# Moving the seven-product FFN's weight-half sums from the Pool engine to the Vector engine

A Trainium2 kernel in raw Bass, reviewed for correctness before it was run.

## The reference

~~~python
import math
import jax
import jax.numpy as jnp
from jax import lax
import numpy as np
D_MODEL = 1024
BATCH = 1
SEQ = 512
DEPTH = 2
DEC_BATCH = 1
DEC_SEQ = 256
PAST_LEN = 128
GRID_W = 64
HEAD_DIM = 64
D_MIX = D_MODEL
A_HEADS = 4
A_DIM = A_HEADS * HEAD_DIM
A_LORA_W = 32
A_LORA_A = 32
A_LORA_G = 64
B_HEADS = 8
B_DIM = B_HEADS * HEAD_DIM
NA_KH_MAX = 8
NA_KW = 16
C_DIM = D_MIX - A_DIM - B_DIM
C_GROUPS = C_DIM // HEAD_DIM
HY_ORDER = 2
HY_BANDS = 16
HY_EMB = 1 + 2 * HY_BANDS
HY_FF = 64
HY_FAST_DECAY_PCT = 0.3
HY_SLOW_DECAY_PCT = 1.5
HY_TARGET = 1e-2
D_FF = 2816
NORM_EPS = 1e-5
GN_EPS = 64e-5
A_COLS = 3 * A_DIM + 2 * A_LORA_W + 2 * A_LORA_A + A_LORA_G
B_COLS = 3 * B_DIM
C_COLS = (HY_ORDER + 1) * C_DIM
N_PROJ = A_COLS + B_COLS + C_COLS
kernel_name = 'hybrid_bidir_rwkv7_natten2d_hyena_encoder'
def rms_norm(x, g):
    xf = x.astype(jnp.float32)
    y = xf * lax.rsqrt(jnp.mean(xf * xf, axis=-1, keepdims=True) + NORM_EPS)
    return (y * g.astype(jnp.float32)).astype(x.dtype)
def group_rms_norm(x, g, n_groups):
    xf = x.astype(jnp.float32)
    xg = xf.reshape(xf.shape[:-1] + (n_groups, xf.shape[-1] // n_groups))
    y = xg * lax.rsqrt(jnp.mean(xg * xg, axis=-1, keepdims=True) + NORM_EPS)
    return y.reshape(xf.shape) * g.astype(jnp.float32)
def swiglu(x, w_in, w_out):
    gate, up = jnp.split(x @ w_in, 2, axis=-1)
    return (jax.nn.silu(gate) * up) @ w_out
def shift_prev(x):
    return jnp.pad(x, ((0, 0), (1, 0), (0, 0)))[:, :-1]
def shift_next(x):
    return jnp.pad(x, ((0, 0), (0, 1), (0, 0)))[:, 1:]
def wkv7_scan(r, decay, k, v, kk, a, reverse):
    bsz, _, n_h, n = r.shape
    def step(s, inp):
        r_t, w_t, k_t, v_t, kk_t, a_t = inp
        s = (s * w_t[:, :, None, :]
             - jnp.einsum('bhij,bhj->bhi', s, kk_t)[..., None] * (kk_t * a_t)[:, :, None, :]
             + v_t[..., None] * k_t[:, :, None, :])
        return s, jnp.einsum('bhij,bhj->bhi', s, r_t)
    xs = tuple(jnp.swapaxes(t, 0, 1) for t in (r, decay, k, v, kk, a))
    s0 = jnp.zeros((bsz, n_h, n, n), jnp.float32)
    _, o = lax.scan(step, s0, xs, reverse=reverse)
    return jnp.swapaxes(o, 0, 1)
def rwkv7_direction(r, decay, k, v, kk, a, r_k, ln_g, ln_b, reverse):
    o = wkv7_scan(r, decay, k, v, kk, a, reverse)
    mu = jnp.mean(o, axis=-1, keepdims=True)
    var = jnp.mean(jnp.square(o - mu), axis=-1, keepdims=True)
    o = (o - mu) * lax.rsqrt(var + GN_EPS) * ln_g + ln_b
    return o + jnp.sum(r * k * r_k, axis=-1, keepdims=True) * v
def rwkv7_mixer(p, lp):
    bsz, t_len, _ = p.shape
    p = p.astype(jnp.float32)
    p = p + lp['rwkv_mu'] * (0.5 * (shift_prev(p) + shift_next(p)) - p)
    cuts = [A_DIM, 2 * A_DIM, 3 * A_DIM, 3 * A_DIM + 2 * A_LORA_W,
            3 * A_DIM + 2 * A_LORA_W + 2 * A_LORA_A]
    r, k, v, wd, ad, gd = jnp.split(p, cuts, axis=-1)
    wd = wd.reshape(bsz, t_len, 2, A_LORA_W)
    ad = ad.reshape(bsz, t_len, 2, A_LORA_A)
    w_log = -jax.nn.softplus(-(lp['rwkv_w0'] + jnp.einsum('btdr,drc->btdc', jnp.tanh(wd), lp['rwkv_w_up']))) - 0.5
    decay = jnp.exp(-jnp.exp(w_log))
    a = jax.nn.sigmoid(lp['rwkv_a0'] + jnp.einsum('btdr,drc->btdc', ad, lp['rwkv_a_up']))
    g = jax.nn.sigmoid(gd) @ lp['rwkv_g_up']
    def heads(t):
        return t.reshape(t.shape[:-1] + (A_HEADS, HEAD_DIM))
    kk = heads(k * lp['rwkv_k_k'])
    kk = kk / jnp.maximum(jnp.sqrt(jnp.sum(kk * kk, axis=-1, keepdims=True)), 1e-12)
    k_dir = heads(k[:, :, None, :] * (1.0 + (a - 1.0) * lp['rwkv_k_a']))
    decay, a = heads(decay), heads(a)
    r, v = heads(r), heads(v)
    ln_g = lp['rwkv_ln_g'].reshape(A_HEADS, HEAD_DIM)
    ln_b = lp['rwkv_ln_b'].reshape(A_HEADS, HEAD_DIM)
    y_fwd = rwkv7_direction(r, decay[:, :, 0], k_dir[:, :, 0], v, kk, a[:, :, 0],
                            lp['rwkv_r_k'], ln_g, ln_b, False)
    y_bwd = rwkv7_direction(r, decay[:, :, 1], k_dir[:, :, 1], v, kk, a[:, :, 1],
                            lp['rwkv_r_k'], ln_g, ln_b, True)
    return (y_fwd + y_bwd).reshape(bsz, t_len, A_DIM) * g
def neighbourhood_attention(p, rpb):
    bsz, t_len, _ = p.shape
    rows = t_len // GRID_W
    kh = min(NA_KH_MAX, rows)
    q, k, v = jnp.split(p, 3, axis=-1)
    def grid(t):
        return t.reshape(bsz, rows, GRID_W, B_HEADS, HEAD_DIM)
    q = grid(q) * (HEAD_DIM ** -0.5)
    k, v = grid(k), grid(v)
    col = jnp.arange(GRID_W)
    col_start = jnp.clip(col - NA_KW // 2, 0, GRID_W - NA_KW)
    col_ok = (col[None, :] >= col_start[:, None]) & (col[None, :] < col_start[:, None] + NA_KW)
    dx_idx = jnp.clip(col[None, :] - col[:, None] + NA_KW - 1, 0, 2 * NA_KW - 2)
    def row_block(r):
        rs = jnp.clip(r - kh // 2, 0, rows - kh)
        kb = lax.dynamic_slice_in_dim(k, rs, kh, axis=1)
        vb = lax.dynamic_slice_in_dim(v, rs, kh, axis=1)
        qr = lax.dynamic_index_in_dim(q, r, axis=1, keepdims=False)
        dy_idx = rs + jnp.arange(kh) - r + NA_KH_MAX - 1
        bias = rpb[:, dy_idx[None, :, None], dx_idx[:, None, :]].astype(jnp.float32)
        s = jnp.einsum('bqhd,bkwhd->bhqkw', qr, kb).astype(jnp.float32) + bias
        s = jnp.where(col_ok[:, None, :], s, -jnp.inf)
        pr = jax.nn.softmax(s.reshape(bsz, B_HEADS, GRID_W, kh * GRID_W), axis=-1)
        pr = pr.reshape(s.shape).astype(vb.dtype)
        return jnp.einsum('bhqkw,bkwhd->bqhd', pr, vb)
    o = lax.map(row_block, jnp.arange(rows))
    return jnp.moveaxis(o, 0, 1).reshape(bsz, t_len, B_DIM)
def hyena_filters(seq_len, lp):
    f32 = jnp.float32
    t = jnp.linspace(0.0, 1.0, seq_len, dtype=f32)[:, None]
    w = 2.0 * math.pi * jnp.arange(seq_len, dtype=f32)[:, None] / seq_len
    f = jnp.linspace(1e-4, HY_BANDS - 1, HY_BANDS, dtype=f32)[None, :]
    z = jnp.concatenate([t, jnp.cos(f * w), -jnp.sin(f * w)], axis=-1)
    freq = lp['hy_sin_freq'].astype(f32)
    h = jnp.sin(freq * (z @ lp['hy_ff_w1'].astype(f32) + lp['hy_ff_b1'].astype(f32)))
    h = jnp.sin(freq * (h @ lp['hy_ff_w2'].astype(f32) + lp['hy_ff_b2'].astype(f32)))
    h = (h @ lp['hy_ff_w3'].astype(f32)).reshape(seq_len, 2, HY_ORDER, C_DIM)
    max_decay = math.log(HY_TARGET) / HY_FAST_DECAY_PCT
    min_decay = math.log(HY_TARGET) / HY_SLOW_DECAY_PCT
    deltas = jnp.linspace(min_decay, max_decay, C_DIM, dtype=f32)
    h = h * jnp.exp(-t * jnp.abs(deltas))[:, None, None, :]
    h_fwd, h_bwd = h[:, 0], h[:, 1]
    kern = jnp.concatenate([h_fwd, jnp.zeros((1, HY_ORDER, C_DIM), f32), jnp.flip(h_bwd[1:], axis=0)], axis=0)
    return kern / jnp.sum(jnp.abs(kern), axis=0, keepdims=True)
def fft_long_conv(u, kern_fft, seq_len):
    u_fft = jnp.fft.rfft(u, n=2 * seq_len, axis=1)
    return jnp.fft.irfft(u_fft * kern_fft[None], n=2 * seq_len, axis=1)[:, :seq_len]
def hyena_mixer(p, lp):
    seq_len = p.shape[1]
    cw = lp['hy_conv_w']
    p = shift_prev(p) * cw[0] + p * cw[1] + shift_next(p) * cw[2] + lp['hy_conv_b']
    v, x1, x2 = jnp.split(p.astype(jnp.float32), HY_ORDER + 1, axis=-1)
    kern_fft = jnp.fft.rfft(hyena_filters(seq_len, lp), axis=0)
    d_skip = lp['hy_bias'].astype(jnp.float32)
    z = x1 * (fft_long_conv(v, kern_fft[:, 0], seq_len) + v * d_skip[0])
    return x2 * (fft_long_conv(z, kern_fft[:, 1], seq_len) + z * d_skip[1])
def encoder_layer(x, lp):
    x = x + 0.5 * swiglu(rms_norm(x, lp['norm_ffn1']), lp['ffn1_w_in'], lp['ffn1_w_out'])
    h = rms_norm(x, lp['norm_mix'])
    proj = h @ lp['w_in']
    pa, pb, pc = jnp.split(proj, [A_COLS, A_COLS + B_COLS], axis=-1)
    ya = rwkv7_mixer(pa, lp)
    yb = group_rms_norm(neighbourhood_attention(pb, lp['na_rpb']), lp['na_out_norm'], B_HEADS)
    yc = group_rms_norm(hyena_mixer(pc, lp), lp['hy_out_norm'], C_GROUPS)
    mixed = jnp.concatenate([ya, yb, yc], axis=-1).astype(x.dtype)
    x = x + mixed @ lp['w_out']
    x = x + 0.5 * swiglu(rms_norm(x, lp['norm_ffn2']), lp['ffn2_w_in'], lp['ffn2_w_out'])
    return x
def encoder_trunk(x, params, final_norm):
    for layer in range(DEPTH):
        lp = {name: arr[layer] for name, arr in params.items()}
        x = encoder_layer(x, lp)
    return rms_norm(x, final_norm)
def setup_inputs(seed: int = 0) -> dict:
    key = jax.random.key(seed)
    ks = iter(jax.random.split(key, 40))
    f32 = jnp.float32
    L = DEPTH
    def normal(shape, scale):
        return jax.random.normal(next(ks), shape, f32) * scale
    def uniform(shape, lo, hi):
        return jax.random.uniform(next(ks), shape, f32, lo, hi)
    def gain(shape):
        return 1.0 + 0.05 * jax.random.normal(next(ks), shape, f32)
    return {
        'x_prompt': normal((BATCH, SEQ, D_MODEL), 1.0),
        'x_sample': normal((DEC_BATCH, DEC_SEQ, D_MODEL), 1.0),
        'norm_ffn1': gain((L, D_MODEL)),
        'ffn1_w_in': normal((L, D_MODEL, 2 * D_FF), D_MODEL ** -0.5),
        'ffn1_w_out': normal((L, D_FF, D_MODEL), D_FF ** -0.5),
        'norm_mix': gain((L, D_MODEL)),
        'w_in': normal((L, D_MODEL, N_PROJ), D_MODEL ** -0.5),
        'rwkv_mu': uniform((L, A_COLS), 0.0, 1.0),
        'rwkv_w0': uniform((L, 2, A_DIM), -5.0, -0.5),
        'rwkv_w_up': normal((L, 2, A_LORA_W, A_DIM), 0.5 * A_LORA_W ** -0.5),
        'rwkv_a0': normal((L, 2, A_DIM), 0.5),
        'rwkv_a_up': normal((L, 2, A_LORA_A, A_DIM), 0.5 * A_LORA_A ** -0.5),
        'rwkv_g_up': normal((L, A_LORA_G, A_DIM), A_LORA_G ** -0.5),
        'rwkv_k_k': 0.85 + normal((L, A_DIM), 0.05),
        'rwkv_k_a': 1.0 + normal((L, A_DIM), 0.05),
        'rwkv_r_k': normal((L, A_HEADS, HEAD_DIM), 0.1),
        'rwkv_ln_g': gain((L, A_DIM)),
        'rwkv_ln_b': normal((L, A_DIM), 0.02),
        'na_rpb': normal((L, B_HEADS, 2 * NA_KH_MAX - 1, 2 * NA_KW - 1), 0.1),
        'na_out_norm': gain((L, B_DIM)),
        'hy_conv_w': normal((L, 3, C_COLS), 3 ** -0.5),
        'hy_conv_b': normal((L, C_COLS), 0.02),
        'hy_ff_w1': normal((L, HY_EMB, HY_FF), HY_EMB ** -0.5),
        'hy_ff_b1': normal((L, HY_FF), 0.5),
        'hy_ff_w2': normal((L, HY_FF, HY_FF), HY_FF ** -0.5),
        'hy_ff_b2': normal((L, HY_FF), 0.5),
        'hy_ff_w3': normal((L, HY_FF, 2 * HY_ORDER * C_DIM), HY_FF ** -0.5),
        'hy_sin_freq': gain((L, HY_FF)),
        'hy_bias': normal((L, HY_ORDER, C_DIM), 0.1),
        'hy_out_norm': gain((L, C_DIM)),
        'w_out': normal((L, D_MIX, D_MODEL), D_MIX ** -0.5),
        'norm_ffn2': gain((L, D_MODEL)),
        'ffn2_w_in': normal((L, D_MODEL, 2 * D_FF), D_MODEL ** -0.5),
        'ffn2_w_out': normal((L, D_FF, D_MODEL), D_FF ** -0.5),
        'final_norm': gain((D_MODEL,)),
    }
def reference(x_prompt, x_sample, norm_ffn1, ffn1_w_in, ffn1_w_out, norm_mix, w_in,
              rwkv_mu, rwkv_w0, rwkv_w_up, rwkv_a0, rwkv_a_up, rwkv_g_up, rwkv_k_k, rwkv_k_a,
              rwkv_r_k, rwkv_ln_g, rwkv_ln_b, na_rpb, na_out_norm, hy_conv_w, hy_conv_b,
              hy_ff_w1, hy_ff_b1, hy_ff_w2, hy_ff_b2, hy_ff_w3, hy_sin_freq, hy_bias, hy_out_norm,
              w_out, norm_ffn2, ffn2_w_in, ffn2_w_out, final_norm):
    params = {
        'norm_ffn1': norm_ffn1, 'ffn1_w_in': ffn1_w_in, 'ffn1_w_out': ffn1_w_out,
        'norm_mix': norm_mix, 'w_in': w_in,
        'rwkv_mu': rwkv_mu, 'rwkv_w0': rwkv_w0, 'rwkv_w_up': rwkv_w_up, 'rwkv_a0': rwkv_a0,
        'rwkv_a_up': rwkv_a_up, 'rwkv_g_up': rwkv_g_up, 'rwkv_k_k': rwkv_k_k, 'rwkv_k_a': rwkv_k_a,
        'rwkv_r_k': rwkv_r_k, 'rwkv_ln_g': rwkv_ln_g, 'rwkv_ln_b': rwkv_ln_b,
        'na_rpb': na_rpb, 'na_out_norm': na_out_norm,
        'hy_conv_w': hy_conv_w, 'hy_conv_b': hy_conv_b, 'hy_ff_w1': hy_ff_w1, 'hy_ff_b1': hy_ff_b1,
        'hy_ff_w2': hy_ff_w2, 'hy_ff_b2': hy_ff_b2, 'hy_ff_w3': hy_ff_w3, 'hy_sin_freq': hy_sin_freq,
        'hy_bias': hy_bias, 'hy_out_norm': hy_out_norm,
        'w_out': w_out, 'norm_ffn2': norm_ffn2, 'ffn2_w_in': ffn2_w_in, 'ffn2_w_out': ffn2_w_out,
    }
    y_prompt = encoder_trunk(x_prompt, params, final_norm)
    y_sample = encoder_trunk(x_sample, params, final_norm)
    return (y_prompt, y_sample)
_drawn_inputs = setup_inputs
def setup_inputs(seed=0):
    import zlib
    import numpy as np
    out = dict(_drawn_inputs(seed))
    spreads = {}
    factors = {'rwkv_w_up': 4.124,
     'rwkv_k_k': 3.459,
     'rwkv_ln_g': 2.741,
     'rwkv_ln_b': 3.666,
     'hy_out_norm': 2.742,
     'norm_ffn2': 3.052}
    for name, (base, spread) in spreads.items():
        noise = np.random.default_rng([zlib.crc32(name.encode()), seed]).standard_normal(out[name].shape)
        drawn = base * np.exp(spread * noise) if base else spread * noise
        out[name] = jnp.asarray(drawn.astype(out[name].dtype))
    for name, factor in factors.items():
        out[name] = (out[name] * factor).astype(out[name].dtype)
    return out
~~~

## The kernel before

This version passed the check below.

Parts that the change does not touch are left out, as marked.

~~~python
from contextlib import ExitStack
import numpy as np
import concourse.bass as bass
from concourse import mybir
F32 = mybir.dt.float32
F32R = mybir.dt.float32r
BF16 = mybir.dt.bfloat16
ACT = mybir.ActivationFunctionType
ALU = mybir.AluOpType
AX = mybir.AxisListType
P = 128
LAYERS = 2
D = 1024
KT = D // P
SEQ, DEC = 512, 256
T = SEQ + DEC
SEGS = [(0, SEQ), (SEQ, DEC)]
HALF = T // 2
FF = 2816
FT = FF // P
HD = 64
GRID = 64
A_DIM, B_DIM, C_DIM = 256, 512, 256
A_TILES, C_TILES, QK_TILES, V_TILES = 8, 6, 8, 4
PROJ_TILES = A_TILES + C_TILES + QK_TILES + V_TILES
OUT_TILES = D // P
FF_BLOCKS = [[(0, 6), (6, 6), (12, 5), (17, 5)], [(0, 5), (5, 5), (10, 4), (14, 4), (18, 4)]]
FF_MOST = [max(n for _, n in b) for b in FF_BLOCKS]
FF_OUTS = [2 * OUT_TILES * len(b) for b in FF_BLOCKS]
FF_USES = [2 * FT + len(b) * OUT_TILES for b in FF_BLOCKS]
RAWS, SPLITS = 3, 4
UNITS = 7
HALVES = 2 * SPLITS
KH = KT // 2
M_ORDER = (0, 4, 1, 5, 2, 6, 3, 7)
USES = FF_USES[0] + PROJ_TILES + OUT_TILES + FF_USES[1]
UNIT_BASE, OUT_SLOT = [], []
# ... lines 38 to 42 left out
CH = 64
CHUNKS = T // CH
HB = CHUNKS // 2
GROUPS = CHUNKS // 4
TILES = ((0, 0), (1, 1), (0, 1), (1, 0))
NORM_EPS, GN_EPS = 1e-5, 64e-5
DECAY_SCALE = -float(np.exp(-0.5))
TWO_PI_HI = 6.28125
TWO_PI_LO = float(2 * np.pi - 6.28125)
MAGIC = float(1.5 * 2 ** 23)
PI = 3.1415925
NEG = -1e30
PAIRS, QUADS = 4, 12
KEYS = 256
KEY_BASE = [0, 64, 192, 256, 512, 512]
V_OF = [(0, 1), (4, 5), (5, 6), (2, 3)]
V_COLUMN = [0, 16, 32, 48, 8, 24, 40]
TAIL_ITEMS = [("chain", s) for s in range(2, 8)] + [(n, i, f) for n in ("read", "mean", "var") for i in range(2) for f in range(2)]
TAIL_DONE = len(TAIL_ITEMS) // 2
TURN_ORDER = (4, 5, 0, 1, 2, 3)
INVERSE_ORDER = (4, 5, 0, 1, 2, 3)
EARLY_SPECTRA = ((0, 0), (1, 0))
K_ORDER = (0, 2, 3, 1, 4, 5, 6, 7)
EARLY_UNITS = 4
QUAD_OF = [(hp, 4) for hp in range(PAIRS)] + [(hp, g) for hp in range(PAIRS) for g in (0, 2)]
PCOLS = [("norm_ffn1", 8), ("norm_mix", 8), ("norm_ffn2", 8), ("rwkv_mu", 8), ("rwkv_w0", 4), ("rwkv_a0", 4),
# ... lines 69 to 71 left out
POFF = {}
NPAR = 0
# ... lines 74 to 76 left out
SCOLS = [("lora", 256), ("g_up", 256)]
SOFF = {}
NSMALL = 0
# ... lines 80 to 82 left out
CCOLS = [("ident", 128), ("ones", 128), ("blk", 128), ("masks", 512), ("eye", 64)]
COFF = {}
NCONST = 0
# ... lines 86 to 88 left out
LOW_D, LOW_O, UP_D, UP_O, LOW_S, UP_S, LOW_I, UP_I = range(8)
HCOLS = [("forward", 2560), ("inverse", 2560), ("decay", 1536), ("z", 768)]
HWOFF = {"w1": 0, "w2": 64, "w3": 128, "skip": 128}
NHW = 1152
SKIP_ROW = 64
FOLDS = [(0, (0, 1), (2, 3)), (0, (0, 1), (2, 3)), (1, (4,), (5,))]
FOLD_ORDER = (2, 0, 1)
TAP_TILES = [(0, 1, 2, 3), (4, 5)]
SEG_FOLDS = [(0, 1), (2,)]
TAP_GROUPS = [(0, 0), (1, 0), (0, 1), (1, 1)]
KERNEL_STORES = [(o, a) for o, s in TAP_GROUPS for a in SEG_FOLDS[s]]
FILTER_AT = {2: ("mlp", 1), 5: ("mlp", 2), 7: ("taps", 0, 0, 0), 8: ("taps", 0, 0, 2), 9: ("sum", 0, 0),
# ... lines 101 to 103 left out
FILTER_LAST_IN = [("nrm", 0, 0), ("kern", 1, 1), ("kern", 0, 2), ("kern", 1, 2)]
# ... lines 105 to 107 left out
HOFF = {}
NHY = 0
# ... lines 110 to 122 left out
def build(nc, xT, wa, par_d, small_d, const_d, hy_d, hw_d, bias_d, outT):
    v_rows = nc.dram_tensor("v_rows", (LAYERS, T, B_DIM), F32).ap()
    cqk = nc.dram_tensor("conv_q_k", (LAYERS, C_TILES + QK_TILES, P, T), F32).ap()
    kern_d = nc.dram_tensor("kern_rows", (LAYERS, 2, 3, P, 1024), F32).ap()
    with ExitStack() as ctx:
        def sem(name):
            return ctx.enter_context(nc.semaphore(name))
        ctx.enter_context(nc.sbuf_tensor("fence", [P, 212000], mybir.dt.uint8))
# ... lines 131 to 138 left out
        LIMIT = 229368
        TILE = 4 * T
# ... lines 141 to 151 left out
        Z = fix.at
        Z_SPLIT = Z + 2 * KT * TILE
        Z_MIXED = Z_SPLIT + 2 * SPLITS * 4 * KT * P
        Z_AFTER = Z_MIXED + OUT_TILES * TILE
# ... lines 156 to 227 left out
        STAGES = 3
# ... lines 229 to 240 left out
        NR = rb("NR", [P, CHUNKS, 3, CH])
        Q = rb("Q", [P, CHUNKS, 2, CH])
        M2X = rb("M2X", [P, CHUNKS, 2, CH])
        sq_a = rb("sq_a", [P, CHUNKS, CH])
        DEAD = rb.at
        LATE = DEAD
# ... lines 247 to 252 left out
        ALPHA, RHO, EYE, BETA = range(4)
# ... lines 254 to 256 left out
        SCB, BIASES = 3, 3
# ... lines 258 to 276 left out
        KERN_AT = [(8192, 12288, 26624), (0, 4096, 16384)]
# ... lines 278 to 283 left out
        ps = ctx.enter_context(nc.psum_tensor("ps", [P, 8, 512], F32))
# ... lines 285 to 315 left out
        L = range(LAYERS)
        DI = [(d, i) for d in range(2) for i in range(2)]
        BATCH = 11
        LORA_AT = {0: 0, 1: 1, 2: 2, 3: 3}
        PREPARE_AT = {(4, 1): "decay", (5, 0): "scan", (5, 1): "cum", (5, 2): "rate", (6, 0): "key", (6, 1): "ksum", (6, 2): "keys",
                      (7, 0): "alpha", (7, 2): "feat_ab", (8, 0): "rho", (8, 2): "feat"}
        CHAIN_AT = {0: 2, 1: 3, 2: 4, 3: 5, 4: 6, 6: 7}
        TAIL_AT = {(2, 8): ("read", 0, 0), (2, 9): ("read", 0, 1), (3, 0): ("mean", 0, 0), (3, 1): ("mean", 0, 1),
                   (3, 2): ("var", 0, 0), (3, 3): ("var", 0, 1), (3, 4): ("bonus", 0), (3, 5): ("bonus", 1),
                   (3, 6): ("gate", 0), (3, 8): ("gate", 1)}
        def layer_keys(fn):
            return [(l,) + k for l in L for k in fn()]
# ... lines 328 to 343 left out
        ACT_STAGES = (3, 4, 5, 7, 8, 10)
        VECTOR_STAGES = (0, 1, 2, 3, 4, 5, 6, 7, 9, 10)
        def k_ra():
# ... lines 347 to 349 left out
            for q in range(4):
                for s in range(BATCH):
# ... lines 352 to 364 left out
                    if q == 3 and s in (6, 8):
                        out += [("gate", (s - 6) // 2)]
            out += [("osq", 1, 0), ("osq", 1, 1), ("oln", 1, 0, 0), ("oln", 1, 0, 1), ("oroot", 1, 0)]
            return out + [("oln", 1, 1, 0), ("oln", 1, 1, 1), ("oroot", 1, 1)]
# ... lines 369 to 531 left out
        def whole(n):
            return n - 2 * FT * (n // USES) - sum(in_pair(USES * (n // USES) + u) for u in range(USES - FF_USES[1], n % USES))
        def slot_of(n):
            l, t = n // USES, ffn_of(n)
# ... lines 536 to 543 left out
        def tile_used(n):
            l, t = n // USES, ffn_of(n)
            if t is not None:
                if t[2] == "in":
                    return s_gu, l * 2 * FT + 2 * t[3] + 2
                return s_fo, x_count(l, t[0]) + 16 * t[1] + 2 * t[3] + 2
            u = n % USES - FF_USES[0]
# ... lines 551 to 558 left out
        def slot_free(n):
            l, t = n // USES, ffn_of(n)
            if t is not None and t[0] == 1 and t[3] < 4:
                j0, nj = FF_BLOCKS[1][t[1]]
                last = max(u for u in range(UNITS * nj) if (UNIT_BASE[t[1]] + u) % HALVES // 2 == slot_of(n))
                return s_prod, UNITS * (FT * l + j0) + last + 1
            return tile_used(n - SPLITS)
        def unit_place(j, i):
            b = [n for n, (j0, nj) in enumerate(FF_BLOCKS[1]) if j0 <= j < j0 + nj][0]
            u = UNITS * (j - FF_BLOCKS[1][b][0]) + i
            return b, u, (UNIT_BASE[b] + u) % HALVES
        def unit_tile(w, j, i):
            half = unit_place(j, i)[2]
            return w[:, half // 2, KH * (half % 2):KH * (half % 2) + KH, :]
        def unit_free(l, j, i):
            b, u, _ = unit_place(j, i)
            if u >= HALVES:
                return s_prod, UNITS * (FT * l + j) + i - HALVES + 1
            return s_fo, (x_count(l, 1) + 16 * (b - 1) if b else x_count(l, 2)) + 2 * (4 + u // 2) + 2
        def pair_use(l, j):
            b = unit_place(j, 0)[0]
            return use_base(l, 3) + 2 * j + OUT_TILES * b
        SUM_AT = {1: 0, 2: 0, 4: 1, 5: 0}
        SUM_DONE = {1: 1, 4: 2, 2: 3, 5: 4}
        def unit_raw(l, j, i):
            if i in SUM_AT:
                return wsum[:, SUM_AT[i], :, :]
            n = pair_use(l, j) + (i == 6)
            k = 0 if i == 0 else KH
            return wring[:, n % RAWS, k:k + KH, :]
        def pair_part(i, n):
            for n0, n1, tiles in parts[i]:
                if n0 <= n < n1:
                    return tiles + (n - n0,)
        def released(n):
            if in_pair(n):
                l = n // USES
                j, side = ffn_of(n)[3:]
                return s_ulo, UNITS * (FT * l + j) + (7 if side else 5)
            return s_w, whole(n) + 1
        block = ctx.enter_context(nc.Block())
        @block.sync
        def _(sp):
            def load_tile(n):
                if n >= RAWS:
                    sp.wait_ge(*released(n - RAWS))
                k = tile_k(n) * P
                sp.dma_start(wring[:, n % RAWS, :, :].rearrange("p k m -> p (k m)")[:, 0:k],
                             wa[n // USES, n % USES][:, 0:k]).then_inc(s_wa[n % RAWS], 16)
            def load_params(l):
                sp.dma_start(par[:, :], par_d[l]).then_inc(s_par, 16)
# ... lines 610 to 619 left out
            for l in L:
# ... lines 621 to 626 left out
                for n in range(C_TILES + QK_TILES):
# ... lines 628 to 632 left out
                    load_tile(USES * l + FF_USES[0] + A_TILES + 5 + n)
                for u in range(FF_USES[0] + A_TILES + 5 + C_TILES + QK_TILES, FF_USES[0] + PROJ_TILES + RAWS):
                    load_tile(USES * l + u)
                for tt in range(6):
# ... lines 637 to 680 left out
                for i, done in enumerate([("dft", 1, FOLD_ORDER[-1]), ("inv", 1, 1)]):
                    sp.wait_ge(*hp.at(l, *done))
                    sp.dma_start(x[:, 4 * i:4 * i + 4, :], outT[:, 4 * i:4 * i + 4, :]).then_inc(s_back[i], 16)
                for u in range(FF_USES[0] + PROJ_TILES + RAWS, USES):
                    if l + 1 < LAYERS and u == USES - FF_USES[1] // 2:
                        sp.wait_ge(s_g, 20 * (l + 1))
                        load_params(l + 1)
                    load_tile(USES * l + u)
            for c in range(KT):
                sp.wait_ge(s_fin, c + 1)
                sp.dma_start(outT[:, c, :], hout[:, c, :]).then_inc(s_out, 16)
            sp.wait_ge(s_out, 16 * KT)
        @block.gpsimd
        def _(pool):
            def load_decay(s):
                g = TAP_TILES[s]
                pool.dma_start(dec[:, 0:len(g), :].rearrange("p g c -> p (g c)"),
                               hy_d[:, HOFF["decay"] + 256 * g[0]:HOFF["decay"] + 256 * g[0] + 256 * len(g)]).then_inc(s_dec, 16)
            def load_table(a):
                n, i0 = (4, 4 * a) if a < 2 else (2, 8)
                forward_d = hy_d[:, HOFF["forward"]:HOFF["forward"] + 2560].rearrange("p (t i c) -> p t i c", t=2, c=P)
                pool.dma_start(tables[a % 2][:, :, 0:n, :], forward_d[:, :, i0:i0 + n, :]).then_inc(s_tab[a % 2], 16)
            def filter_taps(l, n):
                o, s = TAP_GROUPS[n]
                for p in TAP_TILES[s]:
                    pool.wait_ge(*fa.at(l, "abs", o, p))
                    if p == TAP_TILES[s][0]:
                        if n:
                            po, ps_ = TAP_GROUPS[n - 1]
                            pool.wait_ge(*fv.at(l, "scaled", po, SEG_FOLDS[ps_][-1]))
                        m = pool.tensor_copy(acc[:, :], taps[:, p % 2, :])
                    else:
                        pool.wait_ge(*fg.at(l, "acc", o, p - 1))
                        m = pool.tensor_tensor(acc[:, :], acc[:, :], taps[:, p % 2, :], ALU.add)
                    m.then_inc(*fg.inc(l, "acc", o, p))
                if s == 0:
                    pool.wait_ge(*fg.at(l, "acc", o, 3))
                    load_table(1)
            def store_kernel(l, n):
                o, s = TAP_GROUPS[n]
                for a in SEG_FOLDS[s]:
                    pool.wait_ge(*fv.at(l, "scaled", o, a))
                    pool.dma_start(kern_d[l, o, a], kst[:, :, :].rearrange("p k c -> p (k c)")).then_inc(s_kst, 16)
            def weight_sums(l, j):
                J, n = FT * l + j, pair_use(l, j)
                for t in (n, n + 1):
                    pool.wait_ge(s_wa[t % RAWS], 16 * (t // RAWS + 1))
                g1, g2 = [wring[:, n % RAWS, k:k + KH, :] for k in (0, KH)]
                u1, u2 = [wring[:, (n + 1) % RAWS, k:k + KH, :] for k in (0, KH)]
                if J:
                    pool.wait_ge(s_ulo, UNITS * (J - 1) + 6)
                pool.tensor_tensor(wsum[:, 0, :, :], u1, u2, ALU.add).then_inc(s_wsum, 1)
                pool.tensor_tensor(wsum[:, 1, :, :], g1, u1, ALU.subtract).then_inc(s_wsum, 1)
                pool.wait_ge(s_ulo, UNITS * J + 2)
                pool.tensor_tensor(wsum[:, 0, :, :], wsum[:, 0, :, :], g1, ALU.subtract).then_inc(s_wsum, 1)
                pool.wait_ge(s_wsum, 4 * J + 3)
                pool.wait_ge(s_ulo, UNITS * J + 3)
                pool.tensor_tensor(wsum[:, 0, :, :], g2, wsum[:, 0, :, :], ALU.subtract).then_inc(s_wsum, 1)
            for l in L:
                pool.wait_ge(s_gu, 2 * l * FT + 1)
                pool.dma_start(w12[0:64, :], hw_d[l, 0:64, 0:HWOFF["w3"]]).then_inc(s_hz, 16)
                pool.dma_start(hwt[0:SKIP_ROW + 1, :], hw_d[l, 0:SKIP_ROW + 1, HWOFF["w3"]:NHW]).then_inc(s_hz, 16)
                pool.dma_start(hz[0:33, :], hy_d[0:33, HOFF["z"]:HOFF["z"] + T]).then_inc(s_hz, 16)
                load_decay(0)
                load_table(0)
                for n in range(len(TAP_GROUPS)):
                    filter_taps(l, n)
                    store_kernel(l, n)
                    if n == 1:
                        pool.wait_ge(*fv.at(l, "eo", 1, 3))
                        load_decay(1)
                        pool.wait_ge(*fp.at(l, "kern", 1, 0))
                        load_table(2)
                pool.wait_ge(s_const, 16)
                pool.wait_ge(s_spill, 16 * (l + 1))
                pool.wait_ge(s_h, 8 * (2 * l + 2))
                pool.wait_ge(s_sq, 8 * (3 * l + 2))
                for t in feat:
                    m = pool.tensor_copy(t[:, :, EYE, :], eye_b(CHUNKS))
                m.then_inc(s_clear, 1)
                for j in range(FT):
                    weight_sums(l, j)
        @block.tensor
        def _(pe):
            pe_last = [None]
            norms = [0]
            gns = [0]
            def mm(out, lhsT, rhs, start=True, stop=True):
                return pe.matmul(out, lhsT, rhs, start=start, stop=stop)
            def mm3(out, lhs, rhs, start, stop):
                mm(out, lhs[0], rhs[0], start, False)
                mm(out, lhs[0], rhs[1], False, False)
                return mm(out, lhs[1], rhs[0], False, stop)
            def norm():
                pe.wait_ge(s_const, 16)
                pe.wait_ge(s_acc, 7 * (norms[0] + 1))
                for f in range(2):
                    mm(bank(6 + f, HALF), cs("ones"), rstd[:, f * HALF:(f + 1) * HALF]).then_inc(s_sum, 1)
                norms[0] += 1
            def tile_in(n):
                pe.wait_ge(s_w, whole(n) + 1)
                return wh[:, slot_of(n), :, :], wl[:, slot_of(n), :, :]
            def w_k(w, c):
                return w[0][:, c, :], w[1][:, c, :]
            def h_k(c, cols):
                return hh[:, c, cols], hl[:, c, cols]
            def filters(l, unit, block):
                job = FILTER_AT.get(unit)
                if job is None:
                    return
                if block:
                    pe.wait_ge(s_xup, x_count(l, 0) + 16 * block)
                if job[0] == "mlp":
                    n = job[1]
                    if n == 1:
                        pe.wait_ge(s_hz, 48 * (l + 1))
                    else:
                        pe.wait_ge(*fa.at(l, "sin", 1))
                    for s, (t0, tn) in enumerate(SEGS):
                        if n == 1:
                            m = mm(ps[0:64, 4 + s, 0:tn], w12[0:33, 0:64], hz[0:33, t0:t0 + tn])
# ... lines 802 to 849 left out
            def ffn(l):
                n = use_base(l, 0)
                u0 = l * 2 * FT
                hbase = KT * hmade[0]
                hmade[0] += 1
# ... lines 855 to 895 left out
            def product(l, j, i):
                J = FT * l + j
                b = 3 * (j % 2) + (0, 2, 0, 1, 0, 2, 0)[i]
                pe.wait_ge(s_ulo, UNITS * J + i + 1)
                high, low = unit_tile(wh, j, i), unit_tile(wl, j, i)
                for k in range(KH):
                    if j == 0:
                        pe.wait_ge(s_g, 20 * l + 5 * k + (1, 2, 3, 4, 5, 4, 5)[i])
                    gh, gl, _, at = pair_part(k, i)
                    m = mm3_onto(bank(b, HALF), (high[:, k, :], low[:, k, :]), (gh[:, at, :], gl[:, at, :]),
                            k == 0 and i in (0, 1, 3), k == KH - 1, i in (2, 4, 5, 6))
                m.then_inc(s_prod, 1)
            def ffn_pairs(l):
                n = use_base(l, 3)
                for b, (j0, nj) in enumerate(FF_BLOCKS[1]):
                    for j in range(j0, j0 + nj):
                        J = FT * l + j
# ... lines 913 to 934 left out
                    for m_ in range(OUT_TILES):
                        w = tile_in(n)
                        n += 1
                        for hf_ in (1, 0):
# ... lines 939 to 944 left out
                            for k in range(nj):
                                if m_ == 0:
                                    pe.wait_ge(s_act1, 2 * (FT * l + j0 + k) + 2 - hf_)
                                m = mm3(bank(4 + v % 4, HALF), w_k(w, k), (ah1[:, k, cols], al1[:, k, cols]),
                                        k == 0, k == nj - 1)
# ... lines 950 to 1098 left out
            def between(l, q, s):
# ... lines 1100 to 1127 left out
                if q == 3 and s in (6, 8):
# ... lines 1129 to 1131 left out
                    else:
                        pe.wait_ge(*ra_.at(l, "gate", 0))
                    lo = SOFF["g_up"] + P * i
                    for f, (t0, tn) in enumerate(SEGS):
                        m = mm(bank(6 + f, tn), small[0:64, lo:lo + P], pa[0:64, 7, t0:t0 + tn])
                    m.then_inc(*rp.inc(l, "gate", i))
            def prepare(l, i):
                pe.wait_ge(*rv.at(l, "ksq", i))
# ... lines 1140 to 1396 left out
        def _(sa):
            A = sa.activation
# ... lines 1399 to 1413 left out
            def split_to(n):
                while split[0] <= min(n, LAYERS * USES - 1):
                    t = split[0]
                    sa.wait_ge(s_wa[t % RAWS], 16 * (t // RAWS + 1))
                    if t >= SPLITS:
                        sa.wait_ge(*slot_free(t))
                    k = tile_k(t)
                    sa.copy(wh[:, slot_of(t), 0:k, :], wring[:, t % RAWS, 0:k, :]).then_inc(s_whi, 1)
                    split[0] += 1
            def square(m, ready, tile=None):
# ... lines 1424 to 1480 left out
            def unit_high(l, j, i):
                if i in SUM_AT:
                    sa.wait_ge(s_wsum, 4 * (FT * l + j) + SUM_DONE[i])
                else:
                    n = pair_use(l, j) + (i == 6)
                    sa.wait_ge(s_wa[n % RAWS], 16 * (n // RAWS + 1))
                sa.wait_ge(*unit_free(l, j, i))
                sa.copy(unit_tile(wh, j, i), unit_raw(l, j, i)).then_inc(s_uhi, 1)
            def hold(l, j, i):
                J = FT * l + j
                sa.wait_ge(s_prod, UNITS * J + i + 1)
                if J:
                    sa.wait_ge(s_exit, 4 * (J - 1) + (1, 2, 3)[i])
                sa.copy(held[i][:, :], bank(3 * (j % 2) + (0, 2, 0)[i], HALF)).then_inc(s_held, 1)
            def act_high1(l, j, t):
                b, _, _ = unit_place(j, 0)
                j0 = FF_BLOCKS[1][b][0]
                sa.wait_ge(s_mul1, 2 * (FT * l + j) + 2 - t)
                if b and j == j0 and t:
                    sa.wait_ge(s_fo, x_count(l, 1) + 16 * b)
                sa.copy(ah1[:, j - j0, t * HALF:(t + 1) * HALF], gated1[:, t, :]).then_inc(s_ahi1, 1)
            def silu_of(l, j, t):
                sa.wait_ge(s_exit, 4 * (FT * l + j) + (3 if t else 1))
                A(silu1[:, t, :], silu1[:, t, :], ACT.Silu).then_inc(s_sil1, 1)
            def ffn_pairs(l):
# ... lines 1506 to 1562 left out
            def pair_second(l, i, ready):
                sa.wait_ge(s_xup, ready)
                gh, _, _, at = pair_part(i, 3)
                A(gh[:, at:at + 3:2, :], x[:, KH + i, :].rearrange("p (a t) -> p a t", a=2), ACT.Copy,
                  scale=prm("norm_ffn2", KH + i)).then_inc(s_ghi, 1)
                for n, made in ((2, 2), (4, 3), (6, 4)):
                    gh, _, ts, at = pair_part(i, n)
                    sa.wait_ge(s_t, 4 * (4 * l + i) + made)
                    sa.copy(gh[:, at, :], ts[:, at, :]).then_inc(s_ghi, 1)
                square(2 * i + 1, 0, KH + i)
            def pair_done(l, p):
                ready = x_count(l, 2) + 2 * p + 2
# ... lines 1575 to 1642 left out
            def rwkv(l):
                for q in range(4):
                    for s in range(BATCH):
# ... lines 1646 to 1656 left out
                        if q == 3 and s in (6, 8):
                            i = (s - 6) // 2
                            sa.wait_ge(*rp.at(l, "gate", i))
                            for f, (t0, tn) in enumerate(SEGS):
                                m = sa.copy(pa[:, i, t0:t0 + tn], bank(6 + f, tn))
                            m.then_inc(*ra_.inc(l, "gate", i))
            def gn(tile):
                n = gns[0]
# ... lines 1665 to 1814 left out
        def _(ve):
# ... lines 1816 to 1818 left out
            TT, TS, STT = ve.tensor_tensor, ve.tensor_scalar, ve.scalar_tensor_tensor
            M, AD, SU = ALU.mult, ALU.add, ALU.subtract
# ... lines 1821 to 1828 left out
            def split_to(n):
                while split[0] <= min(n, LAYERS * USES - 1):
                    t = split[0]
                    ve.wait_ge(s_whi, whole(t) + 1)
                    k = tile_k(t)
                    TT(wl[:, slot_of(t), 0:k, :], wring[:, t % RAWS, 0:k, :], wh[:, slot_of(t), 0:k, :].bitcast(F32), SU)\
                        .then_inc(s_w, 1)
                    split[0] += 1
# ... lines 1837 to 1843 left out
            def low_h(gain, c):
                n = KT * hmade[0] + c
                ve.wait_ge(s_hhi, n + 1)
                STT(hl[:, c, :], x[:, c, :], prm(gain, c), hh[:, c, :].bitcast(F32), M, SU).then_inc(s_h, 1)
                if c == KT - 1:
                    hmade[0] += 1
# ... lines 1850 to 1873 left out
            def filters(l, unit):
# ... lines 1875 to 1891 left out
                if job and job[0] == "taps":
# ... lines 1893 to 1895 left out
                    for p in (p0, p0 + 1):
# ... lines 1897 to 1911 left out
                        TT(se[:, p - g0, :], tf, tb, AD)
                        TT(so[:, p - g0, :], tf, tb, SU).then_inc(*fv.inc(l, "eo", o, p))
                if job and job[0] == "sum":
                    _, o, s = job
# ... lines 1916 to 1920 left out
                if job and job[0] == "kern":
                    _, o, a = job
                    k = KERNEL_STORES.index((o, a))
                    ve.wait_ge(*fa.at(l, "odd", o, a))
                    ve.wait_ge(*fv.at(l, "nrm", o, FOLDS[a][0]))
                    if 6 * l + k:
                        ve.wait_ge(s_kst, 16 * (6 * l + k))
                    TT(kst[:, 0:2, :].rearrange("p t c -> p (t c)"), bank(4), kodd[:, :], AD)
                    TT(kst[:, 2:4, :].rearrange("p t c -> p (t c)"), bank(4), kodd[:, :], SU).then_inc(*fv.inc(l, "kern", o, a))
                    ve.wait_ge(*fv.at(l, "kern", o, a))
                    TT(kst[:, :, :], kst[:, :, :], nrm[:, :].unsqueeze(1).broadcast_to([P, 4, 256]), M)\
                        .then_inc(*fv.inc(l, "scaled", o, a))
            def ffn(l, cap):
                n = use_base(l, 0)
                for b, (j0, nj) in enumerate(FF_BLOCKS[0]):
                    for j in range(j0, j0 + nj):
                        split_to(min(n + 3, cap))
                        n += 2
                        for hf_ in range(2):
                            u = l * 2 * FT + 2 * j + hf_
                            cols = slice(hf_ * HALF, (hf_ + 1) * HALF)
                            ve.wait_ge(s_gu, u + 1)
                            if u >= 2:
                                ve.wait_ge(s_act, u - 1)
                            TT(silu[:, u % 2, :], bank(2 * (u % 2), HALF), rstd[:, cols], M).then_inc(s_gate, 1)
                            TT(gated[:, u % 2, :], bank(2 * (u % 2) + 1, HALF), rstd[:, cols], M).then_inc(s_up, 1)
                            ve.wait_ge(s_silu, u + 1)
                            ve.wait_ge(s_up, u + 1)
                            TT(gated[:, u % 2, :], silu[:, u % 2, :], gated[:, u % 2, :], M).then_inc(s_mul, 1)
                            ve.wait_ge(s_ahi, u + 1)
                            TT(al_[:, j - j0, cols], gated[:, u % 2, :], ah[:, j - j0, cols].bitcast(F32), SU)\
                                .then_inc(s_act, 1)
                            filters(l, 2 * j + hf_)
                    last = b == len(FF_BLOCKS[0]) - 1
                    for m in range(OUT_TILES):
                        split_to(min(n + 2, cap))
                        n += 1
                        for hf_ in range(2):
                            add_out(l, 0, 16 * b + 2 * m + hf_, 0.5, 4)
                        if last and m:
                            x_done("norm_mix", m - 1)
                x_done("norm_mix", OUT_TILES - 1)
            def unit_low(l, j, i):
                J = FT * l + j
                ve.wait_ge(s_uhi, UNITS * J + i + 1)
                if i == 4:
                    ve.wait_ge(s_wsum, 4 * J + 4)
                TT(unit_tile(wl, j, i), unit_raw(l, j, i), unit_tile(wh, j, i).bitcast(F32), SU).then_inc(s_ulo, 1)
            def first_gate(l, j):
                J, b = FT * l + j, 3 * (j % 2) + 1
                ve.wait_ge(s_prod, UNITS * J + 4)
                ve.wait_ge(s_held, 3 * J + 1)
                step(TT(bank(b, HALF), bank(b, HALF), held[0][:, :], AD))
                TT(silu1[:, 0, :], bank(b, HALF), rstd[:, 0:HALF], M).then_inc(s_exit, 1)
            def second_up(l, j):
                J, b = FT * l + j, 3 * (j % 2)
                ve.wait_ge(s_prod, UNITS * J + 5)
                ve.wait_ge(s_held, 3 * J + 2)
                TT(gated1[:, 1, :], bank(b, HALF), held[1][:, :], AD).then_inc(s_exit, 1)
                ve.wait_ge(s_exit, 4 * J + 2)
                TT(gated1[:, 1, :], gated1[:, 1, :], rstd[:, HALF:T], M)
            def second_gate(l, j):
                J, b = FT * l + j, 3 * (j % 2) + 2
                ve.wait_ge(s_prod, UNITS * J + 6)
                ve.wait_ge(s_held, 3 * J + 3)
                step(TT(bank(b, HALF), bank(b, HALF), held[2][:, :], AD))
                TT(silu1[:, 1, :], bank(b, HALF), rstd[:, HALF:T], M).then_inc(s_exit, 1)
            def first_up(l, j):
                J, b = FT * l + j, 3 * (j % 2)
                ve.wait_ge(s_prod, UNITS * J + 7)
                step_on(TT(gated1[:, 0, :], bank(b, HALF), rstd[:, 0:HALF], M), s_exit, 4 * J + 4)
            def gate_up(l, j, t):
                J = FT * l + j
                ve.wait_ge(s_sil1, 2 * J + t + 1)
                TT(gated1[:, t, :], silu1[:, t, :], gated1[:, t, :], M).then_inc(s_mul1, 1)
            def act_low1(l, j, t):
                J, j0 = FT * l + j, FF_BLOCKS[1][unit_place(j, 0)[0]][0]
                cols = slice(t * HALF, (t + 1) * HALF)
                ve.wait_ge(s_ahi1, 2 * J + 2 - t)
                TT(al1[:, j - j0, cols], gated1[:, t, :], ah1[:, j - j0, cols].bitcast(F32), SU).then_inc(s_act1, 1)
            def ffn_pairs(l):
                n = use_base(l, 3)
                after = "norm_ffn1" if l + 1 < LAYERS else None
                for b, (j0, nj) in enumerate(FF_BLOCKS[1]):
                    n += 2 * nj
                    split[0] = n
                    last = b == len(FF_BLOCKS[1]) - 1
                    cap = LAYERS * USES - 1 if last else n + OUT_TILES - 1
# ... lines 2009 to 2055 left out
            def pair_first(l, i):
                _, gl, ts, at = pair_part(i, 1)
                gain, g0 = prm("norm_ffn2", i), 4 * l + i
                ve.wait_ge(s_y, g0 + 1)
                STT(ts[:, at, :], x[:, i, HALF:T], gain, y1[:, :], M, SU).then_inc(s_t, 1)
                gh, gl0, _, at0 = pair_part(i, 0)
                ve.wait_ge(s_ghi, 6 * g0 + 1)
                STT(gl0[:, at0, :], x[:, i, 0:HALF], gain, gh[:, at0, :].bitcast(F32), M, SU).then_inc(s_g, 1)
                add_squares(2 * i)
            def pair_second(l, i):
                gain, g0 = prm("norm_ffn2", KH + i), 4 * l + i
                _, _, t1, a1 = pair_part(i, 1)
                _, _, t2, a2 = pair_part(i, 2)
                _, _, t3, a3 = pair_part(i, 4)
                _, _, t4, a4 = pair_part(i, 6)
                ve.wait_ge(s_t, 4 * g0 + 1)
                STT(t2[:, a2, :], x[:, KH + i, HALF:T], gain, t1[:, a1, :], M, SU).then_inc(s_t, 1)
                ve.wait_ge(s_t, 4 * g0 + 2)
                TT(t3[:, a3, :], t2[:, a2, :], y1[:, :], SU).then_inc(s_t, 1)
                STT(t4[:, a4, :], x[:, KH + i, 0:HALF], gain, t2[:, a2, :], M, SU).then_inc(s_t, 1)
                def low(n, highs):
                    gh, gl, ts, at = pair_part(i, n)
                    ve.wait_ge(s_ghi, 6 * g0 + highs)
                    return TT(gl[:, at, :], ts[:, at, :], gh[:, at, :].bitcast(F32), SU)
                low(1, 2).then_inc(s_g, 1)
                ve.wait_ge(s_t, 4 * g0 + 4)
                low(2, 4).then_inc(s_g, 1)
                gh, gl, _, at = pair_part(i, 3)
                STT(gl[:, at:at + 3:2, :], x[:, KH + i, :].rearrange("p (a t) -> p a t", a=2), gain,
                    gh[:, at:at + 3:2, :].bitcast(F32), M, SU).then_inc(s_g, 1)
                low(4, 5)
                low(6, 6).then_inc(s_g, 1)
# ... lines 2088 to 2141 left out
            def batch(l, q, s, g):
# ... lines 2143 to 2146 left out
                X = M2X[:, h, 1, :]
# ... lines 2148 to 2187 left out
            def prepare(l, q, part):
# ... lines 2189 to 2198 left out
                elif part == "cum":
                    TT(tmp[:, 0, :], tmp[:, 2, :], tmp[:, 0, :], SU).then_inc(*rv.inc(l, "cum", q))
                elif part == "rate":
                    step(TS(kf, tmp[:, 1, :], prm("rwkv_k_a", i), dpar[:, 16 + i:17 + i], M, AD))
# ... lines 2203 to 2270 left out
            def ocen(l, d, i, *banks):
                ve.wait_ge(*rp.at(l, "mean", d, i))
                ve.wait_ge(*rv.at(l, "oread", d, i))
                for f in range(2):
                    m = TT(half_cols(olocal[d], i, f), half_cols(olocal[d], i, f), units(banks[f]), SU)
                m.then_inc(*rv.inc(l, "ocen", d, i))
            def onorm(l, d, i):
# ... lines 2278 to 2321 left out
            def tail_item(l, n):
# ... lines 2323 to 2332 left out
                if kind == "mean":
                    ve.wait_ge(*rp.at(l, "mean", 1, i, f))
                    ve.wait_ge(*rv.at(l, "oread", 1, i, f))
                    TT(o, o, units(7), SU).then_inc(*rv.inc(l, "ocen", 1, i, f))
            def tail_end(l, i):
                ve.wait_ge(*rv.at(l, "onorm", 1, i))
                step(STT(mixed[:, i, :], flat(olocal[1][:, i, :, :]), prm("rwkv_ln_g", i), mixed[:, i, :], M, AD))
                ve.wait_ge(*ra_.at(l, "gate", i))
                TT(mixed[:, i, :], mixed[:, i, :], pa[:, i, :], M).then_inc(*rv.inc(l, "done", i))
            def gn(tile, gain, c):
# ... lines 2343 to 2349 left out
            def hyena(l):
                ve.wait_ge(s_kl, 96 * (l + 1))
                for o in range(2):
                    for j, a in enumerate(FOLD_ORDER):
                        b = 2 * (j % 2)
                        ve.wait_ge(*ha.at(l, "odd", o, a))
                        TT(xab[:, 0, :], bank(b), odd[:, j % 2, :], AD)
                        TT(xab[:, 1, :], bank(b), odd[:, j % 2, :], SU).then_inc(*hv.inc(l, "take", o, a))
                        if o and j == 2:
                            split_to(use_base(l, 2))
# ... lines 2360 to 2375 left out
                        TT(sums[:, a, 0, :], yab[:, 0, :], yab[:, 1, :], AD)
                        TT(sums[:, a, 1, :], yab[:, 0, :], yab[:, 1, :], SU).then_inc(*hq.inc(l, "sums", o, a))
                    if o == 0:
                        tail_end(l, 0)
# ... lines 2380 to 2401 left out
            def low_mixed(l, place):
                k = K_ORDER[place]
                ve.wait_ge(s_mhi, 8 * l + place + 1)
                TT(ml[:, k, :], mixed[:, k, :], mh[:, k, :].bitcast(F32), SU).then_inc(s_m, 1)
            def attention(l):
                def smooth(k):
# ... lines 2408 to 2623 left out
def kernel(**inputs):
# ... lines 2625 to 2628 left out
    args = [nc.dram_tensor(n, v.shape, mybir.dt.from_np(v.dtype), kind="ExternalInput").ap() for n, v in arrays.items()]
    args.append(nc.dram_tensor("outT", (P, KT, T), F32, kind="ExternalOutput").ap())
# ... lines 2631 to 2635 left out
~~~

## The change

The second feed-forward forms each gate/up pair from seven products whose stationary operands include sums and differences of weight halves. This change takes those four sums per pair off Pool and puts them on Vector, next to the low-part splits that already read them. The first two sums are made just before unit 0's low part. The shared buffer `wsum[:, 0]` is advanced right after the low parts of units 1 and 2, so Vector's program order and the existing `s_uhi` waits replace Pool's waits on `s_ulo`.

~~~diff
--- before.py
+++ after.py
@@ -720,23 +720,8 @@
                 o, s = TAP_GROUPS[n]
                 for a in SEG_FOLDS[s]:
                     pool.wait_ge(*fv.at(l, "scaled", o, a))
                     pool.dma_start(kern_d[l, o, a], kst[:, :, :].rearrange("p k c -> p (k c)")).then_inc(s_kst, 16)
-            def weight_sums(l, j):
-                J, n = FT * l + j, pair_use(l, j)
-                for t in (n, n + 1):
-                    pool.wait_ge(s_wa[t % RAWS], 16 * (t // RAWS + 1))
-                g1, g2 = [wring[:, n % RAWS, k:k + KH, :] for k in (0, KH)]
-                u1, u2 = [wring[:, (n + 1) % RAWS, k:k + KH, :] for k in (0, KH)]
-                if J:
-                    pool.wait_ge(s_ulo, UNITS * (J - 1) + 6)
-                pool.tensor_tensor(wsum[:, 0, :, :], u1, u2, ALU.add).then_inc(s_wsum, 1)
-                pool.tensor_tensor(wsum[:, 1, :, :], g1, u1, ALU.subtract).then_inc(s_wsum, 1)
-                pool.wait_ge(s_ulo, UNITS * J + 2)
-                pool.tensor_tensor(wsum[:, 0, :, :], wsum[:, 0, :, :], g1, ALU.subtract).then_inc(s_wsum, 1)
-                pool.wait_ge(s_wsum, 4 * J + 3)
-                pool.wait_ge(s_ulo, UNITS * J + 3)
-                pool.tensor_tensor(wsum[:, 0, :, :], g2, wsum[:, 0, :, :], ALU.subtract).then_inc(s_wsum, 1)
             for l in L:
                 pool.wait_ge(s_gu, 2 * l * FT + 1)
                 pool.dma_start(w12[0:64, :], hw_d[l, 0:64, 0:HWOFF["w3"]]).then_inc(s_hz, 16)
                 pool.dma_start(hwt[0:SKIP_ROW + 1, :], hw_d[l, 0:SKIP_ROW + 1, HWOFF["w3"]:NHW]).then_inc(s_hz, 16)
@@ -757,10 +742,8 @@
                 pool.wait_ge(s_sq, 8 * (3 * l + 2))
                 for t in feat:
                     m = pool.tensor_copy(t[:, :, EYE, :], eye_b(CHUNKS))
                 m.then_inc(s_clear, 1)
-                for j in range(FT):
-                    weight_sums(l, j)
         @block.tensor
         def _(pe):
             pe_last = [None]
             norms = [0]
@@ -1959,14 +1942,30 @@
                             add_out(l, 0, 16 * b + 2 * m + hf_, 0.5, 4)
                         if last and m:
                             x_done("norm_mix", m - 1)
                 x_done("norm_mix", OUT_TILES - 1)
+            def weight_sums(l, j):
+                J, n = FT * l + j, pair_use(l, j)
+                for t in (n, n + 1):
+                    ve.wait_ge(s_wa[t % RAWS], 16 * (t // RAWS + 1))
+                g1, u1, u2 = wring[:, n % RAWS, 0:KH, :], wring[:, (n + 1) % RAWS, 0:KH, :], wring[:, (n + 1) % RAWS, KH:KT, :]
+                TT(wsum[:, 0, :, :], u1, u2, AD).then_inc(s_wsum, 1)
+                TT(wsum[:, 1, :, :], g1, u1, SU).then_inc(s_wsum, 1)
+            def next_sum(l, j, k):
+                J, n = FT * l + j, pair_use(l, j)
+                gate = wring[:, n % RAWS, KH * k:KH * k + KH, :]
+                ve.wait_ge(s_wsum, 4 * J + (1, 3)[k])
+                TT(wsum[:, 0, :, :], *((gate, wsum[:, 0, :, :]) if k else (wsum[:, 0, :, :], gate)), SU).then_inc(s_wsum, 1)
             def unit_low(l, j, i):
                 J = FT * l + j
+                if i == 0:
+                    weight_sums(l, j)
                 ve.wait_ge(s_uhi, UNITS * J + i + 1)
                 if i == 4:
                     ve.wait_ge(s_wsum, 4 * J + 4)
                 TT(unit_tile(wl, j, i), unit_raw(l, j, i), unit_tile(wh, j, i).bitcast(F32), SU).then_inc(s_ulo, 1)
+                if i in (1, 2):
+                    next_sum(l, j, i - 1)
             def first_gate(l, j):
                 J, b = FT * l + j, 3 * (j % 2) + 1
                 ve.wait_ge(s_prod, UNITS * J + 4)
                 ve.wait_ge(s_held, 3 * J + 1)
~~~

## The check

The check is the build for the chip, then a run in the instruction-level simulator with its race detector on. The run must end, and the outputs must be finite and agree with the reference within bounds. The ways it can end:

A. it passes
B. a data race: two accesses to the same memory (SBUF, PSUM or DRAM) that nothing orders, a PSUM bank conflict among them
C. a semaphore race: a wait that different increments can meet, or an increment or clear that is not ordered with a wait and can change what the wait sees
D. deadlock or hang: instructions wait on each other for ever, whether the build finds the cycle, the simulator stops, or the run times out
E. NaN or inf turns up in an output or on the way
F. wrong values: finite, but they differ from the reference by more than the check allows
G. a read of memory that was never written or still holds another tile's data, or an access out of bounds
H. the build refuses the kernel: no space, an operand or instruction that the hardware rules do not allow, or a check of the builder such as low-precision accumulation
I. the chip stops the program with an error

## The review, before the run

**Arithmetic.** The old Pool chain made `wsum0 = u1+u2`, `wsum1 = g1-u1`, `wsum0 -= g1`, `wsum0 = g2-wsum0`. In `next_sum`, k=0 expands to `(wsum0, gate)` with gate columns `0:KH`, which is wsum0−g1. For k=1 it expands to `(gate, wsum0)` with `KH:KT`, which is g2−wsum0. Operands and order are unchanged, and so are the [128, 4, 128] shapes. The names `TT`, `AD`, `SU` and `pair_use` are in scope.

**Counts on `s_wsum`.** Each pair adds 2 in `unit_low(…,0)`, 1 after unit 1 and 1 after unit 2, so 4 per J. ACT's `SUM_DONE = {1: 1, 4: 2, 2: 3, 5: 4}` still names the right increments. All of them now come from one engine in order, so no wait can be met by a different increment.

**Read after write on Vector.** The Trainium skill's VectorE page warns that same-engine order does not protect this.
- `next_sum` waits 4J+1 or 4J+3 on its own writes.
- `unit_low` for units 1, 2 and 5 waits `s_uhi`. ACT raised that only after `sa.wait_ge(s_wsum, 4 * (FT * l + j) + SUM_DONE[i])`.
- Unit 4 has an explicit wait for 4J+4.

**Overwriting `wsum0` against ACT.**
- Unit 1's ACT read ends before `s_uhi` 7J+2, which `unit_low(…,1)` waits for. `next_sum(…,0)` follows it.
- Unit 2 works the same way with 7J+3.
- For the next pair, `unit_low(J-1,5)` waited 7(J−1)+6, and `unit_low(J-1,4)` covers `wsum1`. Vector order then places `weight_sums` later, so dropping Pool's `s_ulo` wait is sound.

**Overwriting `wsum0` against Vector's own read.** `unit_low(…,1)` reads it and the next TT writes it, with only program order between them. The same holds between unit 5 and the next `weight_sums`. An in-order streaming engine reads ahead of the following write, so this should be accepted. It is still an unsemaphored pair.

**Raw ring.** `released` frees the gate tile at `s_ulo` 7J+5. `next_sum(…,1)` reads g2 before that, and `unit_low(…,4)` waits 4J+4 first. The up tile is freed at 7J+7, after its only sum reads before unit 0. Both reads follow the two `s_wa` waits.

**New blocking edges.** This is the place that deserves least trust.
- Vector now waits for tile n+1 already at unit 0. Inside a block, that load needs `s_ulo` 7(J−1)+5, which is earlier on Vector.
- At a block's first pair it needs out tile 6 split. Unit 0 by itself used to need only tile n, whose slot is freed by out tile 5. A split lead of two, as in `split_to(min(n + 2, cap))` of the first feed-forward, covers this at out tile 4 or later. The pair loop's own calls are not shown.
- ACT's `unit_high(…,1)` now needs Vector to reach `unit_low(…,0)`. The passing version already had ACT's unit 2 waiting on Vector's unit 1 and unit 5 on unit 2, so the two schedules already run in step.
- A cycle needs ACT to issue unit 1 ahead of something Vector wants before unit 0. The likeliest spot is where a block's early units share the stage with the output loop. Nothing shown forces such an order.

**Pool.** After `s_clear` it goes straight to `pool.wait_ge(s_gu, 2 * l * FT + 1)`, which is 45 for layer 1. PE reaches that only after layer 0's pairs and Vector's new low parts are done, so the next layer's filter loads cannot start early over live buffers.

**First use of `wsum` in a layer.** It is still gated by `s_wa` of tile n+1, plus Vector's later program position.

**Engine rules.** Every operand starts at partition 0, so the two-input quadrant hazard does not arise. No PSUM is touched and the instructions remain plain fp32 TTs.

Chances: A 0.77, B 0.06, C 0.02, D 0.10, E 0.01, F 0.02, G 0.01, H 0.01, I 0.00.

Forecast: A

## The result

The version failed with a data race.

~~~text
RaceCondition: Single-core race (core 0)
WRITE(wsum_83) without proper synchronization with prior op READ(wsum_83) which is DVE instruction #1428, but this WRITE is only synchronized with DVE instructions through #1427.
Prior Instruction I-32002 : DVE TensorTensor wait:S[unit_high_ready]>=41 out=[dt.float32r@wl_63_set+2560:[[4096, 128], [1, 512]]] in=[dt.float32@wsum_83_set:[[1024, 128], [1, 512]], dt.float32@wh_62_set+2560:[[4096, 128], [1, 512]]] op=AluOpType.subtract  update:S[unit_split_ready]++1
Current Instruction I-32013 : DVE TensorTensor wait:S[w_tile_loaded2]>=704 out=[dt.float32@wsum_83_set:[[1024, 128], [1, 512]]] in=[dt.float32@wring_50_set+2048:[[3072, 128], [1, 512]], dt.float32@wring_50_set+2560:[[3072, 128], [1, 512]]] op=AluOpType.add  update:S[weight_sums_made]++1
~~~

## The repair

A later version passed the same check. Against the failing version:

~~~diff
--- before.py
+++ after.py
@@ -1942,24 +1942,27 @@
                             add_out(l, 0, 16 * b + 2 * m + hf_, 0.5, 4)
                         if last and m:
                             x_done("norm_mix", m - 1)
                 x_done("norm_mix", OUT_TILES - 1)
             def weight_sums(l, j):
                 J, n = FT * l + j, pair_use(l, j)
                 for t in (n, n + 1):
                     ve.wait_ge(s_wa[t % RAWS], 16 * (t // RAWS + 1))
                 g1, u1, u2 = wring[:, n % RAWS, 0:KH, :], wring[:, (n + 1) % RAWS, 0:KH, :], wring[:, (n + 1) % RAWS, KH:KT, :]
+                if J:
+                    ve.wait_ge(s_ulo, UNITS * (J - 1) + 6)
                 TT(wsum[:, 0, :, :], u1, u2, AD).then_inc(s_wsum, 1)
                 TT(wsum[:, 1, :, :], g1, u1, SU).then_inc(s_wsum, 1)
             def next_sum(l, j, k):
                 J, n = FT * l + j, pair_use(l, j)
                 gate = wring[:, n % RAWS, KH * k:KH * k + KH, :]
                 ve.wait_ge(s_wsum, 4 * J + (1, 3)[k])
+                ve.wait_ge(s_ulo, UNITS * J + 2 + k)
                 TT(wsum[:, 0, :, :], *((gate, wsum[:, 0, :, :]) if k else (wsum[:, 0, :, :], gate)), SU).then_inc(s_wsum, 1)
             def unit_low(l, j, i):
                 J = FT * l + j
                 if i == 0:
                     weight_sums(l, j)
                 ve.wait_ge(s_uhi, UNITS * J + i + 1)
                 if i == 4:
                     ve.wait_ge(s_wsum, 4 * J + 4)
                 TT(unit_tile(wl, j, i), unit_raw(l, j, i), unit_tile(wh, j, i).bitcast(F32), SU).then_inc(s_ulo, 1)
~~~

## Which parts matter

Each of these was run through the same check:

- only the part of the repair at lines 1951 to 1951 (from `TT(wsum[:, 0, :, :], u1, u2, AD).then_inc(s_wsum, 1)`) of the failing version: passed the check
- only the part of the repair at lines 1957 to 1957 (from `TT(wsum[:, 0, :, :], *((gate, wsum[:, 0, :, :]) if k else (wsum[:, 0, `) of the failing version: failed with a data race, as before

## Why

The fault is in the new Vector `weight_sums`. Its first instruction, `TT(wsum[:, 0, :, :], u1, u2, AD)`, overwrites a buffer that the previous pair's `unit_low(…,5)` reads. In the reported case no wait on Vector covers that read. The Pool version had one: `pool.wait_ge(s_ulo, UNITS * (J - 1) + 6)`. The change dropped it and left program order in its place.

The tool's numbers fix the trip.
- The prior instruction waits `unit_high_ready` >= 41. With `UNITS * J + i + 1` and `UNITS = 7`, that is J = 5, i = 5. `SUM_AT` has 5: 0, so this unit reads `wsum[:, 0]`.
- The current instruction waits `w_tile_loaded2` >= 704, which is 16 · 44. So t // 3 = 43 and t % 3 = 2, hence tile 131.
- The second FFN's tiles start at 76 + 26 + 8 = 110. Pair 6 lies in the second block, so its gate tile is 110 + 12 + 8 = 130 and its up tile is 131.
- This is therefore `weight_sums(0, 6)`, against `unit_low(0, 5, 5)`.

The remaining wait comes close but is one increment short. The load of tile 131 waits for `released(128)`. Tile 128 is the gate tile of pair 5, freed at `s_ulo` 7 · 5 + 5 = 40. The DMA's completion therefore proves to Vector that `unit_low(0, 5, 4)` has finished. The next unit's read raises `s_ulo` to 41 and is not covered. This fits the message: the prior read is #1428 and the write is "only synchronized with DVE instructions through #1427".

In the repair, `if J: ve.wait_ge(s_ulo, UNITS * (J - 1) + 6)` asks for 41 when J = 6. That is the increment carried by the flagged read itself. The run with only this part passed, so it is sufficient. It is a true ordering rather than a trick on the checker, because it waits for the reader's completion. It cannot block for ever, since the awaited increment is earlier in Vector's own stream. It also covers `wsum[:, 1]`, whose last reader is unit 4.

The other part, `ve.wait_ge(s_ulo, UNITS * J + 2 + k)` in `next_sum`, neither causes nor cures the reported race. Alone it failed as before, and without it the check passed.

Two things stay open.
- Pairs 1 to 5 raised no report, although for pairs 1 to 4, all in the first block, the load of the up tile gives the same bound, 7(J−1)+5. Some other wait may have ordered them. `second_gate` is a candidate: it waits `s_prod` 7J+6, and `product` raises that only after waiting for the same count of `s_ulo`. Vector's schedule in `ffn_pairs` is left out, so this is not settled.
- It is also not shown why the checker accepts `next_sum` overwriting `wsum[:, 0]` right after units 1 and 2 read it. One visible difference is that `next_sum` itself reads the buffer in place, while `weight_sums` does not.

## On a chip

Harm on a chip is doubtful, and nothing shown measures it. The Trainium skill's TensorE page calls VectorE's queue strict FIFO, and its VectorE page gives `tensor_tensor` no two-port mode, so this later write would have to overtake an earlier full read; that page's measured stale-data failures between two Vector instructions are reads after writes, not writes after reads. The objection shown is the checker's alone.

## The review in hindsight

The review found the exact pair and closed it with an assumption. It wrote of Vector's own read: "The same holds between unit 5 and the next `weight_sums`. An in-order streaming engine reads ahead of the following write, so this should be accepted." Earlier, under ACT's reads, it had declared that "dropping Pool's `s_ulo` wait is sound." That holds for ACT's reads, which the `s_uhi` waits cover, but Pool's wait also covered Vector's own read. The step on Vector's own read treats program order on Vector as an ordering the race detector counts, and this was not checked.

The passing code gave evidence against that. In the first `ffn`, Vector runs `if u >= 2: ve.wait_ge(s_act, u - 1)` before it rewrites `silu` and `gated`. Vector raises `s_act` itself, on the instruction that reads `gated`. That is a same-engine guard of a write after a read, of the kind that `weight_sums` lacked after the move.

The review also had the relevant number, since it noted that the load needs `s_ulo` 7(J−1)+5. Set against unit 5's 7(J−1)+6, that bound is one short. It used the count for the raw ring and to look for a deadlock, not for this overwrite, and put the least trust in the new blocking edges, at 0.10 for D and 0.06 for B. The repaired version passed with those edges still present.

## What to carry to other kernels

When work moves from one engine to another, do not drop a cross-engine wait because both sides now share a queue. Under this race detector, a write after the same engine's read can still be reported, so keep a wait that covers the reader's completion, or an explicit drain. List each removed wait with its exact count, and show which remaining wait reaches that count. A bound one increment short, as 40 against 41 here, does not cover the read.
